# Hybrid layer: SSM and attention mixer, gated FFN, per-layer embedding gate

A Trainium2 kernel in Tile, and a series of changes to it. Each change is traced through the code, then its result is given.

The kernel keeps 256 tokens as two blocks of 128 partitions and runs state-space heads, windowed attention, a gated feed-forward part and a gated embedding in turn, adding the first three into the residual tiles `hres`. Most weight products are formed from split float32r operands as three matmuls, hi·hi, hi·lo and lo·hi, accumulated in PSUM banks, with `PE` under a manual schedule. In the feed-forward part `up` builds each of 11 gate/up column pairs in eight accumulators, using a seven-product 2×2 scheme in `cell_mixed` and plain products in `cell_plain`. The boundary pair, the only one given `before`, runs all four plain cells ahead of the mixed ones, because `left` still transposes and splits the normalised chunks through the same eight-slot pool `ps8`. Weights stream through seven `w` slots and four `wh`/`wl` slots, and the scheduler derives every semaphore and slot release from the tile accesses.

## The inputs

The reference program's inputs, by name, type and shape:

~~~text
x: float32 [1, 256, 2048]
p: float32 [1, 1, 256, 256]
positions: int32 [1, 256]
attn_norm_g: float32 [1, 2048]
w_in: float32 [1, 2048, 8224]
conv_w: float32 [1, 4, 3072]
conv_b: float32 [1, 3072]
dt_bias: float32 [1, 32]
a_log: float32 [1, 32]
d_skip: float32 [1, 32]
ssm_norm_g: float32 [1, 2048]
q_norm_g: float32 [1, 64]
k_norm_g: float32 [1, 64]
sinks: float32 [1, 32]
w_out: float32 [1, 4096, 2048]
ffn_norm_g: float32 [1, 2048]
w_up: float32 [1, 2048, 11264]
ffn_conv_w: float32 [1, 3, 11264]
ffn_conv_b: float32 [1, 11264]
w_down: float32 [1, 5632, 2048]
ple_norm_g: float32 [1, 2048]
w_ple_gate: float32 [1, 2048, 2048]
w_ple_proj: float32 [1, 256, 2048]
ple_post_g: float32 [1, 2048]
~~~

## The kernel

This version passes the check below. Parts that the changes do not touch are left out, as marked.

~~~python
import math
from contextlib import ExitStack
from fractions import Fraction
import numpy as np
import concourse.bass as bass
import concourse.tile as tile
from concourse import mybir
from concourse._compat import with_exitstack
F32 = mybir.dt.float32
F32R = mybir.dt.float32r
I32 = mybir.dt.int32
U16 = mybir.dt.uint16
AF = mybir.ActivationFunctionType
ALU = mybir.AluOpType
AX = mybir.AxisListType
PSUM = bass.MemoryType.PSUM
P = 128
T = 256
NB = T // P
D = 2048
KT = D // P
EPS = 1e-6
NC = 512
KG = 4
KW = 2
WB = 4
WR = 7
LINE = 512
HD = 64
ROPE = 16
HALF = ROPE // 2
THETA = 500000.0
NEG = -3.0e38
DFF = 5632
NPAIR = DFF // NC
SEGS = [2, 2, 2, 2, 2, 1]
PI = Fraction("3.14159265358979323846264338327950288419716939937510582097494459230781640628620899")
ROUND = 12582912.0
def _parts(value, *bits):
    out = []
    for n in bits:
        head = Fraction(round(value * 2**n), 2**n)
        out.append(float(head))
        value -= head
    return out + [float(np.float32(float(value)))]
def _turns(value):
    t = value / (2 * PI)
    return _parts(t - round(t), 13, 26)
@with_exitstack
def hybrid_layer(
    ctx: ExitStack,
    tc: tile.TileContext,
    x,
    xT,
    pT,
    pos,
    gains,
    ssm_cw,
    ffn_cw,
    rows,
    ppg,
# ... lines 62 to 69 left out
):
    nc = tc.nc
    V, S, G, PE = nc.vector, nc.scalar, nc.gpsimd, nc.tensor
    lead = ctx.enter_context(tc.tile_pool(name="lead", bufs=1)).tile([P, 480], F32, tag="lead", name="lead")
    wp = ctx.enter_context(tc.tile_pool(name="wp", bufs=WB))
    act = ctx.enter_context(tc.tile_pool(name="act", bufs=1))
    const = ctx.enter_context(tc.tile_pool(name="const", bufs=1))
    small = ctx.enter_context(tc.tile_pool(name="small", bufs=2))
    mixer = ExitStack()
    ps_acc = mixer.enter_context(tc.tile_pool(name="ps_acc", bufs=2, space=PSUM))
    ps_tr = mixer.enter_context(tc.tile_pool(name="ps_tr", bufs=2, space=PSUM))
    ms_ = ExitStack()
    ps_ms = ms_.enter_context(tc.tile_pool(name="ps_ms", bufs=2, space=PSUM))
    uid = [0]
    def nm(s):
        uid[0] += 1
        return f"{s}_{uid[0]}"
    sizes = {}
    def sb(pool, shape, tag, dt=F32, bufs=None):
        kw = {} if bufs is None else {"bufs": bufs}
        size = math.prod(shape[1:]) * (2 if dt in (mybir.dt.bfloat16, U16) else 4)
        tags = sizes.setdefault(pool.id, {})
        tags[tag] = max(tags.get(tag, 0), -(-size // 32) * 32 * (bufs or pool.bufs))
        return pool.tile(shape, dt, tag=tag, name=nm(tag), **kw)
    def fill(pool):
        n = -sum(sizes[pool.id].values()) % LINE
        if n:
            G.memset(sb(pool, [P, n // 4], "fill", bufs=1), 0.0)
    banks = []
    def bank():
        return banks[0].tile([P, NC], F32, tag="b", name=nm("b"))
    def acc_pair():
        if banks:
            return [bank() for b in range(NB)]
        return [ps_acc.tile([P, NC], F32, tag=f"acc{b}", name=nm(f"acc{b}")) for b in range(NB)]
    def tr_tile():
        if banks:
            return bank()
        return ps_tr.tile([P, NC], F32, tag="tr", name=nm("tr"))
    def ms_tile():
        return ps_ms.tile([P, NC], F32, tag="ms", name=nm("ms"))
    hp = ctx.enter_context(tc.tile_pool(name="hp", bufs=1))
    hres = [sb(hp, [P, D], f"h{b}") for b in range(NB)]
    mix = ExitStack()
    mc = mix.enter_context(tc.tile_pool(name="mc", bufs=1))
    yp_ = mix.enter_context(tc.tile_pool(name="yp", bufs=3))
    xin_ = ExitStack()
    xin = xin_.enter_context(tc.tile_pool(name="xin", bufs=1))
    gn = sb(const, [P, 4 * KT], "gains")
    nc.scalar.dma_start(gn, gains)
    def load_first(k, pieces=1):
        xt = sb(xin, [P, T], "xt", bufs=6)
        nc.sync.dma_start(xt, xT[:, k, :])
        w = sb(wp, [P, KW, NC], "w", bufs=WR)
        n = KW // pieces
        for c in range(0, KW, n):
            cs = slice(c, c + n)
            nc.sync.dma_start(w[:, cs, :], w_in[cs, k // KW, :, (k % KW) * NC : (k % KW + 1) * NC].rearrange("c p n -> p c n"))
        return w, xt
    first = [load_first(0, KW), load_first(1, KW)]
    ps = ms_tile()
    one = nc.const_aps.tensor(1.0, [P, NC], mybir.dt.bfloat16)
    for _ in range(13):
        PE.matmul(ps, lhsT=one[:, :P], rhs=one, start=True, stop=True)
    ident = sb(const, [P, P], "ident")
    V.memset(ident, 1.0)
    G.affine_select(out=ident, in_=ident, compare_op=ALU.is_equal, fill=0.0, base=0, pattern=[[-1, P]], channel_multiplier=1)
    triu = sb(mc, [P, P], "triu")
    sel = sb(mc, [64, 32], "sel")
    V.tensor_tensor(out=sel, in0=ident[:64, :32], in1=ident[:64, 32:64], op=ALU.add)
    V.memset(triu, 1.0)
    G.affine_select(out=triu, in_=triu, compare_op=ALU.is_ge, fill=0.0, base=0, pattern=[[1, P]], channel_multiplier=-1)
    band = sb(mc, [P, 2 * P], "band")
    V.memset(band, 0.0)
    G.affine_select(out=band[:, :P], in_=band[:, :P], compare_op=ALU.is_gt, fill=NEG, base=0, pattern=[[1, P]], channel_multiplier=-1)
    G.affine_select(out=band[:, P:], in_=band[:, P:], compare_op=ALU.is_ge, fill=NEG, base=0, pattern=[[-1, P]], channel_multiplier=1)
    nhalf = sb(const, [P, 16], "nhalf")
    V.memset(nhalf, -0.5)
    G.memset(lead, 0.0)
    junk = sb(const, [P, 1], "junk")
    S.copy(junk, nhalf[:, :1])
    scw = sb(mc, [P, 24 * 5], "scw")
    rw = sb(mc, [P, 256], "rows")
    dtb, alog, dsk, sink = (rw[:, i * 32 : (i + 1) * 32] for i in range(4))
    qg, kg_ = rw[:, 128:192], rw[:, 192:256]
    g_attn, g_ffn, g_ple, g_ssm = (gn[:, i * KT : (i + 1) * KT] for i in range(4))
    posi = sb(const, [P, NB], "posi", I32)
    fill(mc)
    def rstd(ss, n, cols, tag):
        t = sb(small, [P, cols], "rs_t")
        V.tensor_scalar(t, ss, 1.0 / n, EPS, op0=ALU.mult, op1=ALU.add)
        r = sb(small, [P, cols], tag)
        G.tensor_tensor(out=r, in0=t, in1=nhalf[:, :cols], op=ALU.pow)
        return r
    def split(src, hi, lo, scale=None):
        if scale is None:
            S.copy(hi, src)
            V.tensor_tensor(out=lo, in0=src, in1=hi.bitcast(F32), op=ALU.subtract)
        else:
            S.activation(out=hi, in_=src, func=AF.Copy, scale=scale)
            V.scalar_tensor_tensor(out=lo, in0=src, scalar=scale, in1=hi.bitcast(F32), op0=ALU.mult, op1=ALU.subtract)
    def load_raw(src):
        w = sb(wp, [P, KW, NC], "w", bufs=WR)
        nc.sync.dma_start(w.rearrange("p a b -> p (a b)"), src)
        return w
    def split_w(w):
        wh = sb(wp, [P, KW, NC], "wh", F32R)
        wl = sb(wp, [P, KW, NC], "wl", F32R)
        split(w, wh, wl)
        return wh, wl
    def load_w(src):
        return split_w(load_raw(src))
    def products(acc, lhs, w, k0, kt, total, apart=False, halves=False, whole=None):
        wh, wl = w
        order = [(i, b) for i in range(kt) for b in range(NB)]
        if apart:
            order.sort(key=lambda ib: ib[1])
        if halves:
            order = order[:kt]
        for i, b in order:
            k = k0 + i
            hi, lo = lhs(k, b)
            PE.matmul(acc[b], lhsT=hi, rhs=wh[:, i, :], start=(k == 0), stop=False)
            PE.matmul(acc[b], lhsT=hi, rhs=wl[:, i, :], start=False, stop=False)
            PE.matmul(acc[b], lhsT=lo, rhs=wh[:, i, :], start=False, stop=(k == total - 1 or (b == NB - 1 and k + 1 == whole)))
        if halves:
            b = NB - 1
            for c in range(0, NC, NC // 2):
                cs = slice(c, c + NC // 2)
                for i in range(kt):
                    hi, lo = lhs(k0 + i, b)
                    for left, right in ((hi, wh), (hi, wl), (lo, wh)):
                        PE.matmul(
                            acc[b][:, cs],
# ... lines 204 to 208 left out
                        )
    def gemm(acc, lhs, srcs, halves=False, part=None):
        for s, src in enumerate(srcs):
            if part is not None and s not in part:
                continue
            last = s == len(srcs) - 1
            total = len(srcs) * KW
            products(acc, lhs, load_w(src), s * KW, KW, total, last, last and halves, total - KW if halves else None)
    class Lhs:
        def __init__(self, pool, kt, tag):
            self.t = [
                (sb(pool, [P, KG, T], f"{tag}h{g}", F32R), sb(pool, [P, KG, T], f"{tag}l{g}", F32R))
                for g in range((kt + KG - 1) // KG)
            ]
        def part(self, k):
            h, l = self.t[k // KG]
            return h[:, k % KG, :], l[:, k % KG, :]
        def __call__(self, k, b):
            h, l = self.part(k)
            return h[:, b * P : (b + 1) * P], l[:, b * P : (b + 1) * P]
    def transpose_split(src, lhs, k0, gain=None):
        for half in range(2):
            tr = tr_tile().rearrange("p (a t) -> p a t", a=2)
            for i in range(2):
                f = half * 2 + i
                for b in range(NB):
                    PE.transpose(tr[:, i, b * P : (b + 1) * P], src[b][:, f * P : (f + 1) * P], ident)
            k = k0 + half * 2
            if gain is None:
                h, l = lhs.t[k // KG]
                j = k % KG
                split(tr, h[:, j : j + 2, :], l[:, j : j + 2, :])
            else:
                for i in range(2):
                    h, l = lhs.part(k + i)
                    split(tr[:, i, :], h, l, gain[:, k + i : k + i + 1])
    def conv_tile(ps, dst, taps, bias):
        n = len(taps)
        S.activation(out=dst, in_=ps, func=AF.Identity, scale=taps[n - 1], bias=bias)
        for s in range(1, n):
            V.scalar_tensor_tensor(
                out=dst[:, s:], in0=ps[:, : T - s], scalar=taps[n - 1 - s], in1=dst[:, s:], op0=ALU.mult, op1=ALU.add
            )
    def conv_chunk(src, dst, cw, ntap, c0):
        for half in range(2):
            tr = tr_tile().rearrange("p (a t) -> p a t", a=2)
            for i in range(2):
                f = half * 2 + i
                for b in range(NB):
                    PE.transpose(tr[:, i, b * P : (b + 1) * P], src[b][:, f * P : (f + 1) * P], ident)
            for i in range(2):
                f = half * 2 + i
                w = cw[:, (c0 + f) * (ntap + 1) : (c0 + f + 1) * (ntap + 1)]
                conv_tile(tr[:, i, :], dst[:, f, :], [w[:, j : j + 1] for j in range(ntap)], w[:, ntap : ntap + 1])
    def bc(a, n):
        return a.unsqueeze(2).to_broadcast([P, a.shape[1], n])
    def v3(a, m):
        return a.rearrange("p (a b) -> p a b", a=m)
    aT = Lhs(act, KT, "a")
    ssx = sb(small, [P, NB], "ssx", bufs=1)
    rx = sb(const, [P, NB], "rx")
    dtT = sb(small, [64, T], "hsq")
    acc_b, acc_c = acc_pair(), acc_pair()
    with xin_:
# ... lines 273 to 275 left out
        def first_products(k, c):
            wh, wl = parts[k]
            acc = (acc_b, acc_c)[c]
            for part, wt in enumerate((wh, wh, wl)):
                for b in range(NB):
                    PE.matmul(acc[b], lhsT=aT(k, b)[part % 2], rhs=wt[:, c, :], start=(k == 0 and not part), stop=(k == KT - 1 and part == 2))
        dt_ps = ms_tile()
        def dt_products(k):
            hi, lo = aT.part(k)
            PE.matmul(dt_ps[:64, :T], lhsT=dhl[:, k, :], rhs=hi, start=(k == 0), stop=False, skip_group_check=True)
            PE.matmul(dt_ps[:32, :T], lhsT=dhl[:, k, :32], rhs=lo, start=False, stop=(k == KT - 1), skip_group_check=True)
        by_hand = ExitStack()
        by_hand.enter_context(tc.manual_schedule(engines={PE.engine}))
        for k in range(KT):
            w, xt = first[k] if k < len(first) else load_first(k)
            hi, lo = aT.part(k)
            if k == 0:
                V.tensor_scalar_mul(hi, xt, g_attn[:, :1])
                V.scalar_tensor_tensor(out=lo, in0=xt, scalar=g_attn[:, :1], in1=hi.bitcast(F32), op0=ALU.mult, op1=ALU.subtract)
            else:
                split(xt, hi, lo, g_attn[:, k : k + 1])
            wh = sb(wp, [P, KW, NC], "wh", F32R)
            wl = sb(wp, [P, KW, NC], "wl", F32R)
            n = 1 if k < 3 else KW
            for c in range(0, KW, n):
                split(w[:, c : c + n, :], wh[:, c : c + n, :], wl[:, c : c + n, :])
            parts[k] = wh, wl
            if k < KT - 2:
                for c in range(KW):
                    first_products(k, c)
            if k == 8:
# ... lines 307 to 309 left out
                nc.sync.dma_start(posi, pos)
                split(wd, dhl[:, :, :32], dhl[:, :, 32:])
            if k in (5, 9):
                b = k // 4 - 1
# ... lines 314 to 316 left out
            if k in (11, 12, 13):
                for i in range(4 * k - 44, 4 * k - 40):
                    dt_products(i)
        for c in range(KW):
            for k in (KT - 2, KT - 1):
                first_products(k, c)
# ... lines 323 to 327 left out
    def in_chunk(c):
        acc = acc_pair()
        gemm(acc, aT, [w_in[c, g] for g in range(KT // KW)])
        return acc
    def evac_scaled(acc, pool, tag, bufs=None):
        res = []
        for b in range(NB):
            t = sb(pool, [P, NC], f"{tag}{b}", bufs=bufs)
            S.activation(out=t, in_=acc[b], func=AF.Copy, scale=rx[:, b : b + 1])
            res.append(t)
        return res
    def add_to_h(acc, n):
        for b in range(NB):
            hs = hres[b][:, n * NC : (n + 1) * NC]
            V.tensor_tensor(out=hs, in0=hs, in1=acc[b], op=ALU.add)
    def squares(ss, n):
        for b in range(NB):
            sq = sb(small, [P, NC], "hsq")
            S.activation(out=sq, in_=hres[b][:, n * NC : (n + 1) * NC], func=AF.Square, accum_out=ss[:, b, n : n + 1])
    def next_lhs(lhs, n, gain):
        transpose_split([hres[b][:, n * NC : (n + 1) * NC] for b in range(NB)], lhs, 4 * n, gain)
    def finish_rstd(ss, tag):
        s1 = sb(small, [P, NB], "s1")
        V.tensor_reduce(out=s1, in_=ss, axis=AX.X, op=ALU.add)
        return rstd(s1, D, NB, tag)
    def project(lhs, w, i0, ni, after=None):
        for n in range(4):
            acc = acc_pair()
            gemm(acc, lhs, [w[i, n] for i in range(i0 * KG // KW, (i0 + ni) * KG // KW)])
            add_to_h(acc, n)
            if after:
                after(n)
    held = {}
    with tc.tile_pool(name="ssd", bufs=1) as sp, tc.tile_pool(name="dram", bufs=1, space=bass.MemoryType.DRAM) as dp:
        BT = sb(sp, [P, 4, T], "BT")
        CT = sb(sp, [P, 4, T], "CT")
# ... lines 364 to 408 left out
        scr = dp.tile([64, P], F32, tag="scr", name="scr")
# ... lines 410 to 479 left out
        def ssd_gate(g):
            acc = in_chunk(3 + 2 * g)
            zs = []
            for b in range(NB):
                z = sb(sp, [P, NC], f"z{b}")
                S.activation(out=z, in_=acc[b], func=AF.Silu, scale=rx[:, b : b + 1])
                zs.append(z)
            return zs
        def ssd_end(g, y, zs):
            ssy = sb(sp, [P, NB], "ssy", bufs=2)
            for b in range(NB):
                V.tensor_tensor(out=y[b], in0=y[b], in1=zs[b], op=ALU.mult)
                S.activation(out=zs[b], in_=y[b], func=AF.Square, accum_out=ssy[:, b : b + 1])
            ry = rstd(ssy, NC, NB, "ry")
            for b in range(NB):
                V.tensor_scalar_mul(y[b], y[b], ry[:, b : b + 1])
            yT = Lhs(yp_, KG, "y")
            transpose_split(y, yT, 0, g_ssm[:, 4 * g : 4 * g + 4])
            return (yT, w_out, g, 1)
        y = ssd_x(0)
        zs = ssd_gate(0)
        with tc.tile_pool(name="rope", bufs=1) as rp:
# ... lines 502 to 508 left out
            def nearest(dst, src, scale):
                V.tensor_scalar(dst, src, scale, ROUND, op0=ALU.mult, op1=ALU.add)
                V.tensor_scalar_sub(dst, dst, ROUND)
            def add(dst, src, c):
                V.scalar_tensor_tensor(out=dst, in0=src, scalar=c, in1=dst, op0=ALU.mult, op1=ALU.add)
# ... lines 514 to 562 left out
    with tc.tile_pool(name="att_s", bufs=2) as as_, tc.tile_pool(name="att", bufs=2, reuse_waits="tile") as ap_, tc.tile_pool(name="ps_sc", bufs=1, space=PSUM) as ps_sc:
# ... lines 564 to 566 left out
        V.tensor_scalar_mul(nsink, sink, -1.0)
        def tables(first, second, tag):
            own, other = (sb(as_, [P, NB, ROPE], f"{tag}{i}", bufs=1) for i in range(2))
            for hs, gain in ((slice(0, HALF), first), (slice(HALF, ROPE), second)):
                for t, table in ((own, cos_t), (other, sin_t)):
                    if gain is None:
                        V.tensor_copy(t[:, :, hs], table)
                    else:
                        V.tensor_tensor(out=t[:, :, hs], in0=table, in1=gain.unsqueeze(1).to_broadcast([P, NB, HALF]), op=ALU.mult)
            V.tensor_scalar_mul(other[:, :, HALF:], other[:, :, HALF:], -1.0)
            return own, other
# ... lines 578 to 581 left out
        V.tensor_tensor(out=kgain[:, ROPE:], in0=kg_[:, ROPE:], in1=qscaled[:, ROPE:], op=ALU.mult)
        def norm_rope(acc, b, rope, gain=None):
            r = sb(ap_, [P, NC], "qkr")
            S.activation(out=r, in_=acc[b], func=AF.Copy, scale=rx[:, b : b + 1])
# ... lines 586 to 601 left out
        def flipped(dst, n, put):
            half = sb(ap_, [P, 2, n], "half", U16)
            put(half)
            flip = sb(ap_, [P, 2 * n // P, P], "flip", U16)
            nc.sync.dma_start_transpose(flip, half.rearrange("p a n -> p (a n)"))
            G.tensor_copy(dst.bitcast(U16).rearrange("p c (t a) -> p c t a", a=2), flip.rearrange("p (a c) t -> p c t a", a=2))
        def halves(t):
            return t.bitcast(U16).rearrange("p (n a) -> p a n", a=2)
        qTs = {}
        def queries(j, acc):
            qTs[j] = []
            for b in range(NB):
                n = norm_rope(acc, b, qrope)
                qT = sb(ap_, [P, 4, P], f"qT{b}")
                flipped(qT, NC, lambda half: G.tensor_copy(half, halves(n)))
                qTs[j].append(qT)
        kT = sb(ap_, [P, 8, T], "kT", bufs=1)
        def keys(acc):
            for b in range(NB):
                n = norm_rope(acc, b, krope, kgain)
                def twice(half):
                    h5 = half.rearrange("p a (h e d) -> p a h e d", h=8, e=2)
                    for e in range(2):
                        G.tensor_copy(h5[:, :, :, e, :], halves(n).rearrange("p a (h d) -> p a h d", h=8))
                flipped(kT[:, :, b * P : (b + 1) * P], 2 * NC, twice)
        v = []
        def load_v(acc):
            for b in range(NB):
                t = sb(ap_, [P, NC], f"v{b}", bufs=1)
                S.activation(out=t, in_=acc[b], func=AF.Copy, scale=rx[:, b : b + 1])
                v.append(t)
        probs = {}
        def scores(j, b, kvs):
            W = (b + 1) * P
# ... lines 636 to 638 left out
            sc = ps_sc.tile([P, 2, 2 * NC // (2 * W), W], F32, tag="sc", name=nm("sc"))
# ... lines 640 to 649 left out
            def pairs(a):
                return a[:, h0 : h0 + 2 * m].rearrange("p (m e) -> p e m", e=2)
# ... lines 652 to 662 left out
            if b:
                for h in range(2 * m):
                    S.activation(out=s[:, h, :], in_=s[:, h, :], func=AF.Copy, scale=den[:, h : h + 1])
            else:
                V.tensor_tensor(out=s, in0=s, in1=bc(den, W), op=ALU.mult)
            p = s.rearrange("p h w -> p (h w)")
            flipped(p.rearrange("p (c t) -> p c t", t=P), 2 * m * W, lambda half: S.copy(half, halves(p)))
            for kv in kvs:
                probs[j, b, kv] = [s[:, e * m + (kv - kvs[0]) * 2 :, :][:, :2].rearrange("p h (k t) -> p h k t", t=P) for e in range(2)]
        def values(j):
            yT = Lhs(yp_, KG, "y")
            for b in range(NB):
                o = tr_tile()
                for kv in range(2):
                    pT = probs.pop((j, b, kv))
                    vs = slice((2 * j + kv) * HD, (2 * j + kv + 1) * HD)
                    for kb in range(b + 1):
                        for e in range(2):
# ... lines 681 to 687 left out
                            )
                hi, lo = (t[:, :, b * P : (b + 1) * P] for t in yT.t[0])
                split(v3(o, 4), hi, lo)
            held[4 + j] = (yT, w_out, 4 + j, 1)
        def chunk(c, then):
            acc = acc_pair()
            n = KT // KW
            for s in range(n):
                products(acc, aT, load_w(w_in[c, s]), s * KW, KW, KT, s == n - 1)
                if s == n - 1:
                    then(acc)
                yield
        def output(i):
            lhs, w, i0, ni = held.pop(i)
            for n in range(4):
                acc = acc_pair()
                for s in range(2):
                    products(acc, lhs, load_w(w[i0 * 2 + s, n]), s * KW, KW, KG, s == 1)
                    if s == 1:
                        add_to_h(acc, n)
                    yield
        at = {}
        for j, first, value in ((0, (28, 31, 34), 48), (1, (43, 46, 50), 64), (2, (58, 61, 65), 79), (3, (75, 77, 80), 93)):
            for n, (b, kvs) in zip(first, ((0, (0, 1)), (1, (0,)), (1, (1,)))):
                at[n] = lambda j=j, b=b, kvs=kvs: scores(j, b, kvs)
            at[value] = lambda j=j: values(j)
        for n in range(3):
            at[98 + 2 * n] = lambda n=n: squares(ssh, n)
        def q(j):
            return chunk(12 + j, lambda acc: queries(j, acc))
        slot = 0
        with tc.manual_schedule(engines={PE.engine}):
            for part in (
                lambda: chunk(10, keys),
                lambda: q(0),
                lambda: chunk(11, load_v),
                lambda: q(1),
                lambda: output(1),
                lambda: q(2),
                lambda: output(2),
                lambda: q(3),
                *(lambda i=i: output(i) for i in range(3, 8)),
            ):
                for _ in part():
# ... lines 732 to 739 left out
    banks.append(ctx.enter_context(tc.tile_pool(name="ps8", bufs=8, space=PSUM, reuse_waits="tile")))
    pp = ctx.enter_context(tc.tile_pool(name="fcw", bufs=1))
    fcw = sb(pp, [P, 88 * 4], "fcw")
    nc.scalar.dma_start(fcw, ffn_cw)
    fill(pp)
    scratch = ctx.enter_context(tc.tile_pool(name="pe_d", bufs=1, space=bass.MemoryType.DRAM))
    pe_d = scratch.tile([NB, P, D], F32, tag="pe_d", name="pe_d")
    by_hand = tc.manual_schedule(engines={PE.engine})
    by_hand.__enter__()
    with tc.tile_pool(name="ffn", bufs=2) as fp:
        def staged(i):
            return sb(fp, [P, NC], f"c{i}", bufs=1)
        pt_ = sb(fp, [P, 4, T], "uc", bufs=1)[:, :2, :]
        nc.scalar.dma_start(pt_, pT)
        ph, pl = (sb(fp, [P, KG, T], f"g{e}0", F32R)[:, :2, :] for e in "hl")
        split(pt_, ph, pl)
        def embed(n):
            acc = acc_pair()
            gemm(acc, lambda k, b: (ph[:, k, b * P : (b + 1) * P], pl[:, k, b * P : (b + 1) * P]), [w_pe[n, 0]])
            for b in range(NB):
                t = staged(n % 2 * 2 + b)
                V.tensor_copy(t, acc[b])
                nc.scalar.dma_start(pe_d[b, :, n * NC : (n + 1) * NC], t)
        normed = []
        def norm(n):
            t = sb(fp, [P, NB, NC], f"cv{n % 2}", bufs=1)
            for b in range(NB):
                hs = hres[b][:, n * NC : (n + 1) * NC]
                if n:
                    S.activation(out=t[:, b, :], in_=hs, func=AF.Copy, scale=rh[:, b : b + 1])
                else:
                    V.tensor_scalar_mul(t[:, b, :], hs, rh[:, b : b + 1])
            normed.append(t)
        mixed, plain = [], []
        def left(n):
            src = normed[n]
            def flip(half):
                tr = bank().rearrange("p (a t) -> p a t", a=2)
                for i in range(2):
                    f = half * 2 + i
                    for b in range(NB):
                        PE.transpose(tr[:, i, b * P : (b + 1) * P], src[:, b, f * P : (f + 1) * P], ident)
                return tr
            tr = flip(1)
            h, l = (sb(fp, [P, 2, T], f"p{e}{n}", F32R, 1) for e in "hl")
            for i in range(2):
                k = 4 * n + 2 + i
                split(tr[:, i, :], h[:, i, :], l[:, i, :], g_ffn[:, k : k + 1])
            plain.append((h, l))
            F = sb(fp, [P, 4, T], "uc", bufs=1).rearrange("p f (a t) -> p (f a) t", a=2)
            tr = flip(0)
            for i, dst in ((0, F[:, 0:8:7, :]), (1, F[:, 1:3, :])):
                k = 4 * n + i
                S.activation(out=dst, in_=v3(tr[:, i, :], 2), func=AF.Copy, scale=g_ffn[:, k : k + 1])
            for o, x0, x1, op in ((3, 7, 2, ALU.add), (4, 3, 0, ALU.subtract), (5, 0, 7, ALU.subtract), (6, 1, 4, ALU.subtract)):
                V.tensor_tensor(out=F[:, o, :], in0=F[:, x0, :], in1=F[:, x1, :], op=op)
            hi, lo = (sb(act, [P, KG * T], f"a{e}{n}", F32R)[:, : 7 * P].rearrange("p (f t) -> p f t", f=7) for e in "hl")
            split(F[:, :7, :], hi, lo)
            mixed.append((hi, lo))
        def run(acc, lhs, rhs, start, stop):
            (hi, lo), (wh, wl) = lhs, rhs
            PE.matmul(acc, lhsT=hi, rhs=wh, start=start, stop=False)
            PE.matmul(acc, lhsT=hi, rhs=wl, start=False, stop=False)
            PE.matmul(acc, lhsT=lo, rhs=wh, start=False, stop=stop)
        P1, P6, P7, P5, Q2, Q4, Q3, Q22 = range(8)
        A11, A12, A22, S1, S2, S3, S4 = range(7)
        def cell_mixed(acc, q, c, first, last, fresh):
            kp = 2 * q
            wg, wu = (load_raw(w_up[n, kp]) for n in (c, NPAIR + c))
            ta, tb = (sb(fp, [P, KW, NC], t, bufs=1) for t in ("ta", "tb"))
            first_sum = G if fresh else V
            first_sum.tensor_tensor(out=ta[:, 0], in0=wu[:, 0], in1=wg[:, 0], op=ALU.subtract)
            for o, x0, x1 in ((ta[:, 1], wu[:, 1], wu[:, 0]), (tb[:, 0], wu[:, 1], ta[:, 0]), (tb[:, 1], wg[:, 1], tb[:, 0])):
                G.tensor_tensor(out=o, in0=x0, in1=x1, op=ALU.subtract)
            g = split_w(wg)
            v = [sb(fp, [P, NC], f"v{e}", F32R, 1) for e in "hl"]
            split(wu[:, 1], *v)
            a, b = split_w(ta), split_w(tb)
            right = {P1: (g, 0), Q2: (g, 1), P5: (a, 0), P7: (a, 1), P6: (b, 0), Q4: (b, 1)}
            hi, lo = mixed[q]
            left_ = {P1: A11, Q2: A12, Q3: S4, P5: S1, P7: S3, P6: S2, Q4: A22}
            order = (P1, P5, P7, P6, Q4, Q2, Q3) if first and fresh else (P1, Q2, Q3, P5, P7, P6, Q4)
            for m in order:
                f = left_[m]
                if m == Q3:
                    r = v
                else:
                    w, i = right[m]
                    r = [t[:, i, :] for t in w]
                run(acc[m], (hi[:, f, :], lo[:, f, :]), r, first and (fresh or m in (P1, P5, P6, P7)), last and (m in (P1, P5, P6, P7) or not fresh))
        def cell_plain(acc, q, c, first, last, fresh):
            kp = 2 * q + 1
            h, l = plain[q]
            for n, out_ in ((c, (Q2, Q4)), (NPAIR + c, (Q3, Q22))):
                w = load_w(w_up[n, kp])
                for b, m in enumerate(out_):
                    for i in range(KW):
                        bs = slice(b * P, (b + 1) * P)
                        run(
                            acc[m],
                            (h[:, i, bs], l[:, i, bs]),
                            [t[:, i, :] for t in w],
                            first and (not fresh or m == Q22) and i == 0,
                            last and (fresh or m == Q22) and i == KW - 1,
                        )
        def finish(c, us):
            uc = sb(fp, [P, 4, T], "uc", bufs=1)
            for b in range(NB):
                half = sb(fp, [P, 2 * NC], f"half{b}", U16, 1)
                G.tensor_copy(half.rearrange("p (a n) -> p a n", a=2), us[b].bitcast(U16).rearrange("p (n a) -> p a n", a=2))
                flip = sb(fp, [P, 8, P], f"flip{b}", U16, 1)
                nc.sync.dma_start_transpose(flip, half)
                G.tensor_copy(
                    uc[:, :, b * P : (b + 1) * P].bitcast(U16).rearrange("p f (t a) -> p f t a", a=2),
                    flip.rearrange("p (a f) t -> p f t a", a=2),
                )
            cv = sb(fp, [P, 4, T], f"cv{c // NPAIR}", bufs=1)
            for f in range(4):
                w = fcw[:, (4 * c + f) * 4 : (4 * c + f + 1) * 4]
                conv_tile(uc[:, f, :], cv[:, f, :], [w[:, j : j + 1] for j in range(3)], w[:, 3:4])
            return cv
        def up(c, before=None):
            acc = [bank() for _ in range(8)]
            half = KT // KW // 2
            cells = [(cell, q) for q in range(half) for cell in (cell_mixed, cell_plain)]
            if before:
                cells.sort(key=lambda cq: cq[0] is cell_mixed)
            for cell, q in cells:
                if before and cell is cell_plain:
                    before(q)
                cell(acc, q, c, q == 0, q == half - 1, not before)
                if cell is cell_mixed and q == half - 1:
                    c0, y, x, z = (staged(i) for i in range(4))
                    S.copy(c0, acc[P1])
                    V.tensor_tensor(out=x, in0=c0, in1=acc[P6], op=ALU.add)
                    V.tensor_tensor(out=y, in0=x, in1=acc[P5], op=ALU.add)
                    V.tensor_tensor(out=x, in0=x, in1=acc[P7], op=ALU.add)
                    V.tensor_tensor(out=z, in0=x, in1=acc[P5], op=ALU.add)
            for t, m in ((c0, Q2), (x, Q4), (y, Q3), (z, Q22)):
                V.tensor_tensor(out=t, in0=t, in1=acc[m], op=ALU.add)
            cg = finish(c, (c0, x))
            S.activation(out=cg, in_=cg, func=AF.Silu)
            cu = finish(NPAIR + c, (y, z))
            G.tensor_tensor(out=cg, in0=cg, in1=cu, op=ALU.mult)
            return cg
        def boundary(q):
            if q == 0:
                for n in range(3):
                    embed(n)
                norm(0)
                left(0)
                norm(1)
                embed(3)
                left(1)
            elif q < 3:
                norm(q + 1)
                left(q + 1)
        def down(seg, ns, after=None):
            lhs, i0, ni = seg
            for n in ns:
                acc = acc_pair()
                gemm(acc, lhs, [w_down[i, n] for i in range(i0 * KG // KW, (i0 + ni) * KG // KW)])
                add_to_h(acc, n)
                if after:
                    after(n)
        pair = 0
        pending = None
        ssg = sb(small, [P, NB, 4], "ssg", bufs=1)
        for np_ in SEGS:
            gT = Lhs(fp, KG * np_, "g")
            for i in range(np_):
                cg = up(pair + i, None if pair + i else boundary)
                split(cg, gT.t[i][0], gT.t[i][1])
                if pending:
                    down(pending, range(4)[i * 4 // np_ : (i + 1) * 4 // np_])
# ... lines 915 to 917 left out
        def after(n):
            squares(ssg, n)
            if n:
                next_lhs(h2T, n - 1, g_ple)
        down(pending, range(4), after)
    rg = finish_rstd(ssg, "rg")
    with tc.tile_pool(name="ple", bufs=2) as lp:
# ... lines 925 to 933 left out
        for b in range(NB):
            V.scalar_tensor_tensor(out=pe[b], in0=pe[b], scalar=rp_[:, b : b + 1], in1=pgt, op0=ALU.mult, op1=ALU.mult)
        def gate(n, acc, part=None):
            gemm(acc, h2T, [w_pg[n, g] for g in range(KT // KW)], n == 3, part)
        def end(n, acc):
            step = NC if n < 3 else NC // 2
            for b in range(NB):
                for c in range(0, NC, step):
                    ns = slice(n * NC + c, n * NC + c + step)
                    sg = sb(lp, [P, step], f"sg{step}", bufs=4)
                    S.activation(out=sg, in_=acc[b][:, c : c + step], func=AF.Sigmoid, scale=rg[:, b : b + 1])
                    V.tensor_tensor(out=sg, in0=sg, in1=pe[b][:, ns], op=ALU.mult)
                    V.tensor_tensor(out=sg, in0=sg, in1=hres[b][:, ns], op=ALU.add)
                    nc.sync.dma_start(out[b][:, ns], sg)
# ... lines 948 to 954 left out
        for n in range(2, 4):
            acc = acc_pair()
            gate(n, acc)
            end(n, acc)
    by_hand.__exit__(None, None, None)
    fill(small)
def _cols(w, c0, n=NC):
    k = w.shape[0]
    return w[:, c0 : c0 + n].reshape(k // (KW * P), KW, P, n).transpose(0, 2, 1, 3).reshape(k // (KW * P), P, KW * n)
def _layout(a):
    o = {}
# ... lines 966 to 970 left out
    def feat(v):
        return v.reshape(-1, P).T
    o["gains"] = np.concatenate([feat(a[k].reshape(-1)) for k in ("attn_norm_g", "ffn_norm_g", "ple_norm_g", "ssm_norm_g")], axis=1)
    def taps(w, b):
        wb = np.concatenate([w[0], b], axis=0)
        return wb.T.reshape(-1, P, wb.shape[0]).transpose(1, 0, 2).reshape(P, -1)
# ... lines 977 to 980 left out
    w = a["w_in"][0]
    z0, x0, b0, c0, d0, q0 = 0, 2048, 4096, 4608, 5120, 5152
    k0, v0 = q0 + 2048, q0 + 2560
    order = [b0, c0]
    for g in range(4):
        order += [x0 + g * NC, z0 + g * NC]
    order += [k0, v0] + [q0 + g * NC for g in range(4)]
    o["w_in"] = np.stack([_cols(w, c) for c in order])
    o["w_dt"] = w[:, d0 : d0 + 32].reshape(KT, P, 32).transpose(1, 0, 2)
    w = a["w_out"][0]
# ... lines 991 to 1000 left out
def kernel(**inputs):
# ... lines 1002 to 1006 left out
    for name, a in laid.items():
        arrays[f"in_{name}_dram"] = a
        args[name] = nc.dram_tensor(f"in_{name}_dram", a.shape, mybir.dt.from_np(a.dtype), kind="ExternalInput").ap()
    args["out"] = nc.dram_tensor("out_0_dram", (NB, P, D), F32, kind="ExternalOutput").ap()
# ... lines 1011 to 1015 left out
~~~

## The check

Each version is built for the chip and then run in the instruction-level simulator with its race detector on. The run must end, and the outputs must be finite and agree with the reference within bounds. A version can fail by a data race (a PSUM bank conflict among them), a semaphore race, a deadlock, NaN or inf, wrong values, a read of memory that it has not written, or a refusal by the build. The simulator fills memory that was never written with NaN and refuses most reads of bytes that still belong to an earlier tile. Tile gives a tile its slot at its first write; tiles of one tag take their slots in the order in which the code first writes them, while other ready work may be reordered; a deadlock over slots is found when the kernel is built.

## Change 1, to the kernel above

~~~diff
--- before.py
+++ after.py
@@ -780,12 +780,6 @@
                     for b in range(NB):
                         PE.transpose(tr[:, i, b * P : (b + 1) * P], src[:, b, f * P : (f + 1) * P], ident)
                 return tr
-            tr = flip(1)
-            h, l = (sb(fp, [P, 2, T], f"p{e}{n}", F32R, 1) for e in "hl")
-            for i in range(2):
-                k = 4 * n + 2 + i
-                split(tr[:, i, :], h[:, i, :], l[:, i, :], g_ffn[:, k : k + 1])
-            plain.append((h, l))
             F = sb(fp, [P, 4, T], "uc", bufs=1).rearrange("p f (a t) -> p (f a) t", a=2)
             tr = flip(0)
             for i, dst in ((0, F[:, 0:8:7, :]), (1, F[:, 1:3, :])):
@@ -796,6 +790,12 @@
             hi, lo = (sb(act, [P, KG * T], f"a{e}{n}", F32R)[:, : 7 * P].rearrange("p (f t) -> p f t", f=7) for e in "hl")
             split(F[:, :7, :], hi, lo)
             mixed.append((hi, lo))
+            tr = flip(1)
+            h, l = (sb(fp, [P, 2, T], f"p{e}{n}", F32R, 1) for e in "hl")
+            for i in range(2):
+                k = 4 * n + 2 + i
+                split(tr[:, i, :], h[:, i, :], l[:, i, :], g_ffn[:, k : k + 1])
+            plain.append((h, l))
         def run(acc, lhs, rhs, start, stop):
             (hi, lo), (wh, wl) = lhs, rhs
             PE.matmul(acc, lhsT=hi, rhs=wh, start=start, stop=False)
@@ -803,13 +803,11 @@
             PE.matmul(acc, lhsT=lo, rhs=wh, start=False, stop=stop)
         P1, P6, P7, P5, Q2, Q4, Q3, Q22 = range(8)
         A11, A12, A22, S1, S2, S3, S4 = range(7)
-        def cell_mixed(acc, q, c, first, last, fresh):
+        def cell_mixed(acc, q, c, first, last):
             kp = 2 * q
             wg, wu = (load_raw(w_up[n, kp]) for n in (c, NPAIR + c))
             ta, tb = (sb(fp, [P, KW, NC], t, bufs=1) for t in ("ta", "tb"))
-            first_sum = G if fresh else V
-            first_sum.tensor_tensor(out=ta[:, 0], in0=wu[:, 0], in1=wg[:, 0], op=ALU.subtract)
-            for o, x0, x1 in ((ta[:, 1], wu[:, 1], wu[:, 0]), (tb[:, 0], wu[:, 1], ta[:, 0]), (tb[:, 1], wg[:, 1], tb[:, 0])):
+            for o, x0, x1 in ((ta[:, 0], wu[:, 0], wg[:, 0]), (ta[:, 1], wu[:, 1], wu[:, 0]), (tb[:, 0], wu[:, 1], ta[:, 0]), (tb[:, 1], wg[:, 1], tb[:, 0])):
                 G.tensor_tensor(out=o, in0=x0, in1=x1, op=ALU.subtract)
             g = split_w(wg)
             v = [sb(fp, [P, NC], f"v{e}", F32R, 1) for e in "hl"]
@@ -818,7 +816,7 @@
             right = {P1: (g, 0), Q2: (g, 1), P5: (a, 0), P7: (a, 1), P6: (b, 0), Q4: (b, 1)}
             hi, lo = mixed[q]
             left_ = {P1: A11, Q2: A12, Q3: S4, P5: S1, P7: S3, P6: S2, Q4: A22}
-            order = (P1, P5, P7, P6, Q4, Q2, Q3) if first and fresh else (P1, Q2, Q3, P5, P7, P6, Q4)
+            order = (P1, P5, P7, P6, Q4, Q2, Q3) if first else (P1, Q2, Q3, P5, P7, P6, Q4)
             for m in order:
                 f = left_[m]
                 if m == Q3:
@@ -826,8 +824,8 @@
                 else:
                     w, i = right[m]
                     r = [t[:, i, :] for t in w]
-                run(acc[m], (hi[:, f, :], lo[:, f, :]), r, first and (fresh or m in (P1, P5, P6, P7)), last and (m in (P1, P5, P6, P7) or not fresh))
-        def cell_plain(acc, q, c, first, last, fresh):
+                run(acc[m], (hi[:, f, :], lo[:, f, :]), r, first, last and m in (P1, P5, P6, P7))
+        def cell_plain(acc, q, c, first, last):
             kp = 2 * q + 1
             h, l = plain[q]
             for n, out_ in ((c, (Q2, Q4)), (NPAIR + c, (Q3, Q22))):
@@ -839,8 +837,8 @@
                             acc[m],
                             (h[:, i, bs], l[:, i, bs]),
                             [t[:, i, :] for t in w],
-                            first and (not fresh or m == Q22) and i == 0,
-                            last and (fresh or m == Q22) and i == KW - 1,
+                            first and m == Q22 and i == 0,
+                            last and i == KW - 1,
                         )
         def finish(c, us):
             uc = sb(fp, [P, 4, T], "uc", bufs=1)
@@ -861,20 +859,18 @@
         def up(c, before=None):
             acc = [bank() for _ in range(8)]
             half = KT // KW // 2
-            cells = [(cell, q) for q in range(half) for cell in (cell_mixed, cell_plain)]
-            if before:
-                cells.sort(key=lambda cq: cq[0] is cell_mixed)
-            for cell, q in cells:
-                if before and cell is cell_plain:
+            for q in range(half):
+                if before:
                     before(q)
-                cell(acc, q, c, q == 0, q == half - 1, not before)
-                if cell is cell_mixed and q == half - 1:
+                cell_mixed(acc, q, c, q == 0, q == half - 1)
+                if q == half - 1:
                     c0, y, x, z = (staged(i) for i in range(4))
                     S.copy(c0, acc[P1])
                     V.tensor_tensor(out=x, in0=c0, in1=acc[P6], op=ALU.add)
                     V.tensor_tensor(out=y, in0=x, in1=acc[P5], op=ALU.add)
                     V.tensor_tensor(out=x, in0=x, in1=acc[P7], op=ALU.add)
                     V.tensor_tensor(out=z, in0=x, in1=acc[P5], op=ALU.add)
+                cell_plain(acc, q, c, q == 0, q == half - 1)
             for t, m in ((c0, Q2), (x, Q4), (y, Q3), (z, Q22)):
                 V.tensor_tensor(out=t, in0=t, in1=acc[m], op=ALU.add)
             cg = finish(c, (c0, x))
~~~

The boundary pair now alternates `cell_mixed` and `cell_plain` like every other pair, the `fresh` distinction goes, `left` prepares its mixed half first, and `G` takes all four subtractions. Two things are to be checked: whether a `ps8` slot is free for every `bank()` tile that `left` writes inside `up`, and whether each accumulator gets `start` on its first matmul and `stop` on its last.

`banks[0]` is `ps8` with `bufs=8`, and all `bank()` tiles share the tag "b". `boundary(0)` writes eight banks in `embed` and four flips in `left(0)` and `left(1)`; `V.tensor_copy`, `S.activation` and `split` read them out, so those slots return. `cell_mixed` at q = 0 then writes P1, P5, P7, P6, Q4, Q2 and Q3, seven slots. `cell_plain` at q = 0 writes Q22, the eighth.

At q = 1, `before(q)` calls `left(2)`, whose `flip(0)` needs a ninth slot. The accumulators are read only under `if q == half - 1:`, at q = 3, and in the `for t, m in` loop that follows. Reaching q = 3 takes `cell_mixed` at q = 2, which reads `mixed[2]`, which `left(2)` makes from that flip. The flip waits for the accumulators, they wait for q = 3, and q = 3 waits for the flip.

The flags are in order: seven starts come from `cell_mixed` and Q22's from `cell_plain`, and at q = 3 the P stops come from the former and the Q stops from the latter. The slot circle alone stops the build.

Verdict: it deadlocks.

Result: the version deadlocked.

~~~text
DeadlockException: Deadlock detected!
Tile vh_1228_5824 (needed by I-5826, InstTensorCopy from kernel.py::166) is waiting for a slot of tag 'vh' of pool 'ffn' (bufs=1); all of that tag's slots are held by vh_1202_5711.
Tile b_1190_5671 (needed by I-5672, InstMatmult from kernel.py::781) is waiting for a slot of tag 'b' of pool 'ps8' (bufs=8); all of that tag's slots are held by b_1118_5412, b_1119_5413, b_1120_5414, b_1121_5415, b_1122_5416, b_1123_5417, b_1124_5418, b_1125_5419.
Tile wh_1212_5764 (needed by I-5766, InstTensorCopy from kernel.py::166) is waiting for a slot of tag 'wh' of pool 'wp' (bufs=4); all of that tag's slots are held by wh_1200_5707, wh_1204_5715, wh_1206_5719, wh_1209_5746.
[cut]
~~~

## Change 2, to the kernel above

~~~diff
--- before.py
+++ after.py
@@ -839,8 +839,8 @@
                             acc[m],
                             (h[:, i, bs], l[:, i, bs]),
                             [t[:, i, :] for t in w],
-                            first and (not fresh or m == Q22) and i == 0,
-                            last and (fresh or m == Q22) and i == KW - 1,
+                            first and m == Q22 and i == 0,
+                            last and i == KW - 1,
                         )
         def finish(c, us):
             uc = sb(fp, [P, 4, T], "uc", bufs=1)
~~~

The change drops `fresh` from the `start` and `stop` expressions in `cell_plain`, leaving `cell_mixed` and the cell order in `up` alone. Two things are to be checked: whether the first matmul into `acc[Q2]`, `acc[Q4]` and `acc[Q3]` carries `start` in both cell orders, and whether a `stop` from `cell_plain` agrees with any matmul that `cell_mixed` issues into the same bank afterwards.

In the boundary pair `before` is set, so `fresh` is False and the sort puts all four `cell_plain` cells ahead of the `cell_mixed` ones. The first matmul into `acc[Q2]` is therefore `cell_plain` at q = 0, i = 0, the first of the pair `(Q2, Q4)`. Its start is now `first and m == Q22 and i == 0`, which is False. `cell_mixed` adds none, since with `fresh` False it starts only P1, P5, P6 and P7.

`boundary(0)` has just put twelve earlier tiles through the eight `ps8` slots: eight `embed` accumulators and four flips. A matmul without start adds to what the bank holds where its written bits are set, so the one into `acc[Q2]` reads bytes that still belong to an earlier tile. The simulator refuses that read. The Trainium skill's PSUM page says such a matmul adds wherever the written bit is set, so a chip would add stale values wherever earlier matmuls left it set.

For the stops, `cell_plain` at q = 3 now closes Q2, Q4 and Q3 while four `cell_mixed` cells still add to them. That mismatch lies behind the refused first matmul. Other pairs have `fresh` True and keep their flags.

Verdict: it reads memory that it has not written, or goes out of bounds.

Result: the version read memory that it had not written, or went out of bounds.

~~~text
RuntimeError: Attempt to read data for psum tensor b_1122_5416 (id: 178) accessed memory that's potentially conflicting with
  - b_1140_5472 (line 100, id: 186)
~~~

## Change 3, to the kernel above

~~~diff
--- before.py
+++ after.py
@@ -807,9 +807,7 @@
             kp = 2 * q
             wg, wu = (load_raw(w_up[n, kp]) for n in (c, NPAIR + c))
             ta, tb = (sb(fp, [P, KW, NC], t, bufs=1) for t in ("ta", "tb"))
-            first_sum = G if fresh else V
-            first_sum.tensor_tensor(out=ta[:, 0], in0=wu[:, 0], in1=wg[:, 0], op=ALU.subtract)
-            for o, x0, x1 in ((ta[:, 1], wu[:, 1], wu[:, 0]), (tb[:, 0], wu[:, 1], ta[:, 0]), (tb[:, 1], wg[:, 1], tb[:, 0])):
+            for o, x0, x1 in ((ta[:, 0], wu[:, 0], wg[:, 0]), (ta[:, 1], wu[:, 1], wu[:, 0]), (tb[:, 0], wu[:, 1], ta[:, 0]), (tb[:, 1], wg[:, 1], tb[:, 0])):
                 G.tensor_tensor(out=o, in0=x0, in1=x1, op=ALU.subtract)
             g = split_w(wg)
             v = [sb(fp, [P, NC], f"v{e}", F32R, 1) for e in "hl"]
~~~

The change issues the subtraction that fills `ta[:, 0]` on `G` for every pair, where the boundary pair used `V`. Two things are to be checked: whether `tb[:, 0]` is computed from the finished `ta[:, 0]` when both run on `G`, and whether the slots of `w`, `ta` and `tb` are released without waiting on work that itself needs them.

`tb[:, 0]` is `wu[:, 1]` minus `ta[:, 0]`, and the tuple lists the write of `ta[:, 0]` two entries ahead of it. The scheduler records that read after write from the tile accesses and orders it, on one engine as between two. The Trainium skill's GPSIMD page gives each core its own 16 partitions in every instruction, and these patterns are elementwise over all 128, so the core that reads a value is the one that wrote it. All operands are SBUF tiles, which `G` can reach.

For the slots, `ta` and `tb` have one each, `w` seven, `wh` and `wl` four. In the boundary pair `G` already wrote `ta[:, 1]` from `wu` and `tb[:, 1]` from `wg`, so the moved subtraction needs no slot or load that `G` did not already need. The `ta` slot returns once the previous cell's subtraction into `tb[:, 0]` and its `split_w(ta)` have read it. That split needs a `wh` slot. One cell holds three, for `g`, `a` and `b`, and its matmuls free them using its own tiles, `mixed[q]`, complete by then, and accumulators that the move leaves alone. Every wait points to earlier work in the code.

Verdict: it passes the check.

Result: the version passed the check.

## Change 4, to the kernel above

~~~diff
--- before.py
+++ after.py
@@ -846,10 +846,10 @@
             uc = sb(fp, [P, 4, T], "uc", bufs=1)
             for b in range(NB):
                 half = sb(fp, [P, 2 * NC], f"half{b}", U16, 1)
-                G.tensor_copy(half.rearrange("p (a n) -> p a n", a=2), us[b].bitcast(U16).rearrange("p (n a) -> p a n", a=2))
+                S.copy(half.rearrange("p (a n) -> p a n", a=2), us[b].bitcast(U16).rearrange("p (n a) -> p a n", a=2))
                 flip = sb(fp, [P, 8, P], f"flip{b}", U16, 1)
                 nc.sync.dma_start_transpose(flip, half)
-                G.tensor_copy(
+                S.copy(
                     uc[:, :, b * P : (b + 1) * P].bitcast(U16).rearrange("p f (t a) -> p f t a", a=2),
                     flip.rearrange("p (a f) t -> p f t a", a=2),
                 )
~~~

The change moves both U16 copies in `finish`, the one into `half` and the one out of `flip`, from `G` to `S`. Two things are to be checked: whether every 16-bit pattern passes through `S.copy` unchanged, and whether the copy into `uc` accepts its strided patterns, writes all of `uc`, and runs only after `dma_start_transpose` has filled `flip`.

Source and destination of both copies are U16 views, so each element is an integer from 0 to 65535. The Trainium skill's ScalarE page gives that engine FP32 arithmetic, and fp32 holds every integer below 2^24 exactly, so the value written back as U16 is the pattern that was read. The words are never interpreted as floats on the way, so a half-word resembling a NaN is only a number. Both sides lie in SBUF, where a 2-byte write is allowed.

The copy into `uc` has three free dimensions, 4 × 128 × 2 for f, t and a. The largest step is 512 elements, on both sides. Each b writes 1024 half-words, which are 512 of the 1024 F32 words per partition, and the two values of b cover all of `uc`.

`half` is read and `flip` is written by `dma_start_transpose`, issued from `nc.sync`. The scheduler makes that DMA wait for the first `S.copy` and the second `S.copy` wait for its completion. The DMA does not sit on `S`'s queue, and of the tiles in `finish` it needs only `half` from the first `S.copy` and the `flip` slot, which the previous copy out of it returns, so `S` waiting for it blocks neither of these, and `conv_tile` reads `uc` afterwards.

Verdict: it passes the check.

Result: the version passed the check.

## Change 5, to the kernel above

~~~diff
--- before.py
+++ after.py
@@ -818,7 +818,7 @@
             right = {P1: (g, 0), Q2: (g, 1), P5: (a, 0), P7: (a, 1), P6: (b, 0), Q4: (b, 1)}
             hi, lo = mixed[q]
             left_ = {P1: A11, Q2: A12, Q3: S4, P5: S1, P7: S3, P6: S2, Q4: A22}
-            order = (P1, P5, P7, P6, Q4, Q2, Q3) if first and fresh else (P1, Q2, Q3, P5, P7, P6, Q4)
+            order = (P1, P5, P7, P6, Q4, Q2, Q3) if first else (P1, Q2, Q3, P5, P7, P6, Q4)
             for m in order:
                 f = left_[m]
                 if m == Q3:
~~~

The change makes `cell_mixed` use the order that begins P1, P5, P7, P6 for the first cell of every pair, including the boundary pair. Two things are to be checked: whether `start` still falls only on the first matmul into each accumulator when `cell_plain` has run before, and whether the `wh` and `wl` slots can hold `g`, `a` and `b` together until their last matmuls.

In the boundary pair `cell_plain` runs first, with `fresh` False, and at q = 0, i = 0 it gives `start` to Q2, Q4, Q3 and Q22. The start in `cell_mixed` is `first and (fresh or m in (P1, P5, P6, P7))`, which depends on m and not on its place in `order`. Each m occurs once in either tuple, so the eight accumulators get one start each. Each is a [128, 512] F32 tile, a whole 2 KiB bank, so a start in one clears nothing in another. The q = 3 `cell_mixed`, which here carries every stop but Q22's (that one is in `cell_plain`), uses the other tuple as printed.

For the slots, `wh` and `wl` have four each. The order P1, P5, P7, P6, Q4, Q2, Q3 keeps `g` until Q2, past the last use of `b` at Q4, so three slots are held together. The two tiles of `cell_plain` at q = 3 occupy others until its matmuls are done; those come earlier on `PE` and need none of `g`, `a` or `b`. `v` has one slot and is read at Q3, when all its cell's operands are already split. The next cell's tiles wait only on this cell or on earlier work.

Verdict: it passes the check.

Result: the version passed the check.
